# Two-layer decoder: forgetting, differential and memory attention, gated feed-forward, final norm

A Trainium2 kernel in Tile, and a series of changes to it. Each change is traced through the code, then its result is given.

Operands are split into a high F32R part and a low remainder, and each product with a weight block is formed on the tensor engine from three matmuls that accumulate in one of eight PSUM banks, four tags with two slots each. Each layer projects queries, keys and values, runs heads in pairs, and lets `out_proj` add the attention output to the residual kept in `xh` and `xl`. The gate-up product is then built in quads of seven half-size products, and all but the last group of the down projection is added piece by piece into the `res` tile, by feature blocks in layer 0 and by token rows in layer 1. ScalarE makes the high parts and the activations, VectorE most remainders and sums, and DMA queues stream the weights through rotating slots. Data dependencies between tiles and the release of slots order all engines.

## The inputs

The reference program's inputs, by name, type and shape:

~~~text
x: float32 [1, 512, 1024]
mem: float32 [1, 256, 1024]
attn_norm_g: float32 [2, 1024]
mem_norm_g: float32 [2, 1024]
w_mem_kv: float32 [2, 1024, 512]
w_out: float32 [2, 1024, 1024]
ffn_norm_g: float32 [2, 1024]
w_gate_up: float32 [2, 1024, 5632]
w_down: float32 [2, 2816, 1024]
a_w_in: float32 [1, 1024, 2572]
a_b_f: float32 [1, 12]
b_w_in: float32 [1, 1024, 1024]
b_lambda_q1: float32 [1, 64]
b_lambda_k1: float32 [1, 64]
b_lambda_q2: float32 [1, 64]
b_lambda_k2: float32 [1, 64]
b_subln_g: float32 [1, 128]
kv_norm_g: float32 [1024]
w_kv_shared: float32 [1024, 1536]
final_norm_g: float32 [1024]
~~~

## The kernel

This version passes the check below. Parts that the changes do not touch are left out, as marked.

~~~python
import math
from contextlib import ExitStack
import numpy as np
import concourse.bass as bass
import concourse.tile as tile
from concourse import mybir
from concourse._compat import with_exitstack
F32 = mybir.dt.float32
F32R = mybir.dt.float32r
AF = mybir.ActivationFunctionType
ALU = mybir.AluOpType
AX = mybir.AxisListType
PSUM = bass.MemoryType.PSUM
P = 128
S = 512
D = 1024
NKB = D // P
NT = S // P
HD = 64
NMEM = 256
FOX = 768
NFOX = 12
DFF = 2816
NFF = DFF // P
EPS = 1e-6
BIG = 1e30
LAMBDA_INIT = 0.8 - 0.6 * math.exp(-0.3)
# ... lines 28 to 56 left out
):
# ... lines 58 to 60 left out
    def nm(base):
        count[0] += 1
        return f"{base}_{count[0]}"
    cp = ctx.enter_context(tc.tile_pool(name="cp", bufs=1))
    ps = ctx.enter_context(tc.tile_pool(name="ps", bufs=1, space=PSUM))
    tp = ctx.enter_context(tc.tile_pool(name="tp", bufs=1))
    streams, mixes = ExitStack(), ExitStack()
    def open_pool(stack, name, side=None):
        return stack.enter_context(tc.tile_pool(name=name, bufs=1, side=side, reuse_waits="tile"))
    def bank(tag):
        return ps.tile([P, S], F32, tag=tag, name=nm(tag), bufs=2)
    TAGS = ("acc", "y", "sc", "tr")
    turn = [0]
    def any_bank():
        turn[0] += 1
        return bank(TAGS[turn[0] % 4])
    def two_banks(tag):
        return [bank(tag), bank(tag)]
    def tmp(tag, shape=(P, S), dtype=F32, bufs=1):
        return tp.tile(list(shape), dtype, tag=tag, name=nm(tag), bufs=bufs)
    def work():
        return tmp("work", bufs=4)
    def f32(ap):
        return ap.bitcast(F32)
    def behind(engine):
        e = engine.engine
        return tc.issue_after(next(i for i in reversed(nc.cur_bb.bb.instructions) if i.engine == e))
    def exp_ln_tables():
        tc.keep_in_program_order(act.preload_act_table_set("natural_log_exp_and_others"))
    exp_ln_tables()
    onesr, identr = (cp.tile([P, P], F32R, tag=t, name=t) for t in ("ones", "ident"))
# ... lines 92 to 99 left out
    eps = cp.tile([P, 1], F32, tag="eps", name="eps")
    pool.memset(eps, EPS)
    lnk = {}
    for c in (D, P):
        lnk[c] = cp.tile([P, 1], F32, tag=f"lnk{c}", name=f"lnk{c}")
        pool.memset(lnk[c], -0.5 * math.log(2.0 * c))
    xh = cp.tile([P, NKB, S], F32R, tag="xh", name="xh")
    xl = cp.tile([P, NKB, S], F32R, tag="xl", name="xl")
    m0 = ExitStack()
    m0p = m0.enter_context(tc.tile_pool(name="m0", bufs=1))
    kmem = [p_.tile([P, 2, NMEM], F32, tag=f"kmem{l}", name=f"kmem{l}") for l, p_ in ((0, m0p), (1, cp))]
    vmem = [p_.tile([P, 2, NMEM], F32, tag=f"vmem{l}", name=f"vmem{l}") for l, p_ in ((0, m0p), (1, cp))]
    r8 = cp.tile([P, S], F32, tag="r8", name="r8")
    r1 = cp.tile([P, S], F32, tag="r1", name="r1")
    rc = cp.tile([P, NT], F32, tag="rc", name="rc")
    NG = 7 * 8 + 1
    gains = cp.tile([P, NG], F32, tag="gains", name="gains")
    G_ATTN, G_FFN, G_MEM, G_KV, G_SUB = (0, 8), (16, 24), (32, 40), 48, 56
    CK = 2
    CW = CK * 268
    def load(segs, kb0, nk):
        width = sum(n for _, _, n in segs)
        raw = wp.tile([P, CW], F32, tag="raw", name=nm("raw"), bufs=4)
        v = raw[:, : nk * width].rearrange("p (k c) -> p k c", k=nk)
        off = 0
        for w, c0, n in segs:
            sp.dma_start(
                v[:, :, off : off + n],
                w[kb0 * P : (kb0 + nk) * P, c0 : c0 + n].rearrange("(k p) c -> p k c", p=P),
            )
            off += n
        return v
    def split_into(v, hi, lo, kb0, gain):
        nk = v.shape[1]
        if gain is None:
            act.copy(hi, v)
            dve.tensor_sub(lo, v, f32(hi))
        else:
            for k in range(nk):
                g = gains[:, gain + kb0 + k : gain + kb0 + k + 1]
                act.activation(hi[:, k], v[:, k], AF.Copy, scale=g)
                dve.scalar_tensor_tensor(lo[:, k], v[:, k], g, f32(hi[:, k]), op0=ALU.mult, op1=ALU.subtract)
    def chunk(segs, kb0, nk, gain, by_dma=False):
        v = load(segs, kb0, nk)
        width = v.shape[2]
        hi = wp.tile([P, CW], F32R, tag="whi", name=nm("whi"), bufs=5)
        lo = wp.tile([P, CW], F32R, tag="wlo", name=nm("wlo"), bufs=5)
        hi, lo = [t[:, : nk * width].rearrange("p (k c) -> p k c", k=nk) for t in (hi, lo)]
        if by_dma:
            act.activation(lo, v, AF.Copy, scale=-1.0)
            act.copy(hi, v)
            pool.dma_start(lo, v, accum_op=ALU.add)
        else:
            split_into(v, hi, lo, kb0, gain)
        return hi, lo
    def project(segs, gain, ah, al, outs, nkb, n=S, order=None, by_dma=(), plus=None):
        starts = order or list(range(0, nkb, CK))
        if plus is not None:
            for j in range(len(outs)):
                pe.matmul(outs[j], identr, xl[:, plus + j], start=True, stop=False)
        for kb0 in starts:
            nk = min(CK, nkb - kb0)
            hi, lo = chunk(segs, kb0, nk, gain, kb0 in by_dma)
            for k in range(nk):
                kb = kb0 + k
                first, last = kb == starts[0] and plus is None, kb0 == starts[-1] and k == nk - 1
                for j in range(len(outs)):
                    c = slice(j * P, (j + 1) * P)
                    o = outs[j][:, :n]
                    pe.matmul(o, hi[:, k, c], ah[:, kb, :n], start=first, stop=False)
                    pe.matmul(o, lo[:, k, c], ah[:, kb, :n], start=False, stop=False)
                    pe.matmul(o, hi[:, k, c], al[:, kb, :n], start=False, stop=last)
    def project_rows(segs, gain, ah, al, ntile, evac):
        width = sum(n for _, _, n in segs)
        nch = NKB // CK
        chunks = [None] * nch
        for t0 in range(0, ntile, 2):
            outs = [bank(t) for t in (("acc", "acc") if t0 == 0 else ("y", "tr"))]
            order = list(range(nch)) if t0 == 0 else list(range(nch))[::-1]
            for i, ch in enumerate(order):
                if chunks[ch] is None:
                    chunks[ch] = chunk(segs, ch * CK, CK, gain)
                hi, lo = chunks[ch]
                for k in range(CK):
                    kb = ch * CK + k
                    first, last = i == 0 and k == 0, i == nch - 1 and k == CK - 1
                    for t, o in enumerate(outs):
                        c = slice((t0 + t) * P, (t0 + t + 1) * P)
                        o = o[:, :width]
                        pe.matmul(o, ah[:, kb, c], hi[:, k], start=first, stop=False)
                        pe.matmul(o, al[:, kb, c], hi[:, k], start=False, stop=False)
                        pe.matmul(o, ah[:, kb, c], lo[:, k], start=False, stop=last)
            for t, o in enumerate(outs):
                evac(t0 + t, o)
    def split(src, h, l):
        act.copy(h, src)
        dve.tensor_sub(l, src, f32(h))
    def squares(src, acc, first):
        n = src.shape[-1]
        if first:
            act.activation(acc, src, AF.Square)
        else:
            q = work()
            act.activation(q[:, :n], src, AF.Square)
            dve.tensor_add(acc, acc, q[:, :n])
    def rstd(total, n, count_of, dst):
        y, a = work()[:, :n], work()[:, :n]
        act.activation(y, total, AF.Ln, scale=1.0 / count_of, bias=eps)
        act.activation(y, y, AF.Exp, scale=-0.5, bias=lnk[count_of])
        dve.tensor_mul(a, y, y)
        dve.scalar_tensor_tensor(a, total, count_of * EPS, a, op0=ALU.add, op1=ALU.mult)
        dve.scalar_tensor_tensor(dst, a, -1.5, y, op0=ALU.add, op1=ALU.mult)
    def undo_k(count_of):
        return -((2.0 * count_of) ** 0.5)
    def total_of(acc, n, b):
        pe.matmul(b[:, :n], ones, acc, start=True, stop=True)
        return b[:, :n]
    def columns(rb, ntile, dst):
        b = any_bank()
        for t in range(ntile):
            pe.transpose(b[:, t * P : (t + 1) * P], rb[:, t * P : (t + 1) * P], ident)
        dve.tensor_copy(dst, b[:, : ntile * P].rearrange("p (t c) -> p t c", c=P)[:, :, 0])
    def finish_norm(acc, attention, b):
        r = work()
        rstd(total_of(acc, S, b), S, D, r)
        dve.tensor_scalar_mul(r1, r, undo_k(D))
        if attention:
            dve.tensor_scalar_mul(r8, r, undo_k(D) * HD**-0.5)
    wp = open_pool(streams, "wa", "right")
    with tc.tile_pool(name="start", bufs=1) as st:
        memr = st.tile([P, 2, D], F32, tag="memr", name="memr")
        xr = st.tile([P, NT, D], F32, tag="xr", name="xr")
        grow = st.tile([64, P], F32, tag="grow", name="grow")
        gmem = st.tile([16, P], F32, tag="gmem", name="gmem")
        rm = st.tile([P, NMEM], F32, tag="rm", name="rm")
        rmc = st.tile([P, 2], F32, tag="rmc", name="rmc")
        def fetch(rows, src, nt, ne):
            for e in range(ne):
                for t in range(nt):
                    ec = slice(e * (D // ne), (e + 1) * (D // ne))
                    sp.dma_start(rows[:, t, ec], src[0, t * P : (t + 1) * P, ec])
        def transposed(rows, nt, h, l):
            for kb in range(NKB):
                b = any_bank()
                for t in range(nt):
                    pe.transpose(b[:, t * P : (t + 1) * P], rows[:, t, kb * P : (kb + 1) * P], ident)
                split(b[:, : nt * P], h[:, kb], l[:, kb])
        def row_stats(rows, nt, cols):
            ss, r = st.tile([P, nt], F32, tag=f"ss{nt}", name="ss"), st.tile([P, nt], F32, tag=f"r{nt}", name="r")
            for t in range(nt):
                q = st.tile([P, D], F32, tag="sqr", name=nm("sqr"))
# ... lines 251 to 254 left out
            for t in range(nt):
                d = st.tile([P, P], F32, tag="diag", name=nm("diag"), bufs=4)
# ... lines 257 to 265 left out
        mh = st.tile([P, NKB, NMEM], F32R, tag="mh", name="mh")
        ml = st.tile([P, NKB, NMEM], F32R, tag="ml", name="ml")
        transposed(memr, 2, mh, ml)
        def mem_keys(l):
            kb_ = [any_bank(), any_bank()]
            project([(w_mem_kv[l], 0, 256)], G_MEM[l], mh, ml, kb_, NKB, NMEM)
            if l == 0:
                with behind(act):
                    dve.tensor_copy(rm, row_stats(memr, 2, rmc))
            for j in range(2):
                dve.tensor_mul(kmem[l][:, j], kb_[j][:, :NMEM], rm)
        def mem_values(l):
            def evac(t, o):
                dve.tensor_scalar_mul(vmem[l][:, t], o[:, :NMEM], rmc[:, t : t + 1])
            project_rows([(w_mem_kv[l], 256, 256)], G_MEM[l], mh, ml, 2, evac)
# ... lines 281 to 297 left out
    def causal_mask():
        m = tmp("xacc")
        pool.memset(m[:, : S - P], 0.0)
        sp.dma_start(m[:, S - P :], c_mask)
        dve.tensor_scalar_mul(m[:, S - P :], m[:, S - P :], -BIG)
        return m
    def softmax_rows(sb, w, prob, s_col, mask=None):
        nb = tmp("nb", (P, 1), bufs=6)
        if mask is None:
# ... lines 307 to 313 left out
    def prob_tile(pl, qb):
        return pl.tile([P, 2, max(256, (qb + 1) * P)], F32, tag=f"prob{qb}", name=nm("prob"))
    ALL_KEYS = [[(0, 0)], [(1, 0)]]
    CAUSAL = [[(0, 0)], [(1, 1)], [(2, 2), (3, 3)]]
    zero_first = []
    def make_zero_first(pl):
        zero_first[:] = [
            [pl.tile([P, S], F32R, tag=f"z{h}{i}", name=nm("z")) for i in range(2)] for h in range(2)
        ]
        for pair in zero_first:
            for u in pair:
                pool.memset(f32(u[:, :P]), 0.0)
    def turned(pl, groups, probs, h, z, bufs):
        parts = []
        for group in groups:
# ... lines 329 to 338 left out
            else:
                ph, plo = (pl.tile([P, S], F32R, tag=t, name=nm(t), bufs=bufs) for t in ("ph", "pl"))
# ... lines 341 to 351 left out
    class HeadPair:
        def __init__(self, pl, nkb_of, scores, v, yh, yl, bufs=3, mask=None):
            self.bufs, self.mask = bufs, mask
            self.pl, self.nkb_of, self.scores = pl, nkb_of, scores
            self.v, self.yh, self.yl = v, yh, yl
            self.probs, self.parts = {}, {}
            self.y = None
        def rows(self, half):
            for qb in (2 * half, 2 * half + 1):
                w = self.nkb_of(qb) * P
                pr = prob_tile(self.pl, qb)
                sc, rr = tmp("ssum", (P, 2), bufs=3), tmp("rsum", (P, 2), bufs=3)
                for h in range(2):
                    sb = bank("sc")
                    self.scores(h, qb, sb)
                    softmax_rows(sb, w, pr[:, h], sc[:, h : h + 1], self.mask)
                dve.reciprocal(rr, sc)
                for h in range(2):
                    dve.tensor_scalar_mul(pr[:, h, :w], pr[:, h, :w], rr[:, h : h + 1])
                self.probs[qb] = pr
        def turn(self, h):
            groups = CAUSAL if self.nkb_of(0) == 1 else ALL_KEYS
            self.parts[h] = turned(self.pl, groups, self.probs, h, h, self.bufs)
# ... lines 375 to 389 left out
    def shaped(o, like):
        return o if len(like.shape) == 2 else o.rearrange("p (b c) -> p b c", c=P)
    def expand_values(src, dst, nkb):
        s = src.rearrange("p k (h d) -> p k h d", h=2)
        for h in range(2):
            a, b = (slice(0, HD), slice(HD, P)) if h == 0 else (slice(HD, P), slice(0, HD))
            act.copy(dst[:, :nkb, h, a], s[:, :, h])
            dve.tensor_sub(dst[:, :nkb, h, b], s[:, :, h], f32(dst[:, :nkb, h, a]))
    def value_pairs(pl, nkb):
        return [pl.tile([P, nkb, 2, P], F32R, tag=f"vp{i}", name=nm("vp")) for i in range(2)]
    def stacked(h, q, k, n, st, scale=1.0):
        r, o = slice(h * HD, h * HD + HD), slice(HD - h * HD, P - h * HD)
        Q, K1, K2 = st["q1"][h], st["k1"][h], st["k2"][h]
# ... lines 403 to 411 left out
        sp.dma_start(f32(K2[o, :n]), f32(K2[r, :n]))
    def mem_unit(pl, l, p, q, st, pair, yh, yl, bufs=3):
        def operands():
            for h in range(2):
                stacked(h, q[:, p], kmem[l][:, p], NMEM, st)
            expand_values(vmem[l][:, :, p * P : (p + 1) * P], pair, 2)
        def scores(h, qb, sb):
            c = slice(qb * P, qb * P + P)
            o = sb[:, :NMEM]
            pe.matmul(o, st["q1"][h][:, c], st["k1"][h][:, :NMEM], start=True, stop=False)
            pe.matmul(o, st["q1"][h][:, c], st["k2"][h][:, :NMEM], start=False, stop=True)
        return operands, HeadPair(pl, lambda qb: 2, scores, pair, yh, yl, bufs)
    def run_units(units, todo):
        def made(i):
            if callable(units[i]):
                units[i] = units[i]()
            return units[i]
        made(0)[0]()
        before = None
        for i in range(len(units)):
            unit = made(i)[1]
            unit.rows(0)
            if before:
                before.mix(0)
            unit.rows(1)
            for f in todo.get(i, []):
                f()
            if before:
                before.mix(1)
            if i + 1 < len(units):
                made(i + 1)[0]()
            unit.turn(0)
# ... lines 444 to 446 left out
        before.mix(1)
    H = S // 2
    NP = NKB // 2
    FORMS = {"a11": 0, "a12": 1, "s1": 2, "a22": 3, "s2": 4, "s3": 5, "s4": 6}
    class Quarters:
        def __init__(self, pl):
            self.sh = pl.tile([P, NP, 3 * H], F32R, tag="sh", name=nm("sh"))
            self.sl = pl.tile([P, NP, 3 * H], F32R, tag="sl", name=nm("sl"))
            self.x = pl.tile([P, 4 * D], F32, tag="res", name=nm("res"))
        def block(self, kb):
            return self.x[:, kb * S : (kb + 1) * S]
        def rows(self):
            return self.x.rearrange("p (t d) -> p t d", t=NT)
        def operand(self, form, e):
            i = FORMS[form]
            if i < 4:
                c = slice((i % 2) * H, (i % 2) * H + H)
                return xh[:, 2 * e + i // 2, c], xl[:, 2 * e + i // 2, c]
            c = slice((i - 4) * H, (i - 3) * H)
            return self.sh[:, e, c], self.sl[:, e, c]
        def make(self, e, xg, sm):
            a11, a12, a21, a22 = xg[:, 0, :H], xg[:, 1, :H], xg[:, 0, H:], xg[:, 1, H:]
            s2, s3, s4 = (sm[:, i * H : (i + 1) * H] for i in range(3))
            split(xg[:, :, :H], *(t[:, 2 * e].rearrange("p (a c) -> p a c", a=2) for t in (xh, xl)))
            dve.tensor_sub(s3, a11, a21)
            dve.tensor_sub(a21, a21, a22)
            dve.tensor_sub(s2, a21, a11)
            dve.tensor_add(s4, a12, s2)
            split(xg[:, :, H:], *(t[:, 2 * e + 1].rearrange("p (a c) -> p a c", a=2) for t in (xh, xl)))
            split(sm, self.sh[:, e], self.sl[:, e])
    class Scratch:
        def __init__(self, pl):
            self.pl, self.n = pl, 0
        def half(self, tag):
            return self.pl.tile([P, 2 * H], F32, tag=tag, name=nm(tag))
        def full(self, tag):
            return self.pl.tile([P, 2, S], F32, tag=tag, name=nm(tag))
        def next_half(self):
            self.n += 1
            return self.half(("p1", "u2", "u3")[self.n % 3])
    def out_proj(l, yh, yl, order, qs, sc, ahead):
        acc = tmp("xacc")
        late, xg = [], None
        for o in range(4):
            bs = two_banks(("acc", "sc", "y", "tr")[o])
            if o == 3:
                ahead()
            project([(w_out[l], o * 256, 256)], None, yh, yl, bs, NKB, order=order, by_dma=(0, 4), plus=2 * o)
            for f in late:
                f()
            late = []
            for j in range(2):
                kb = 2 * o + j
                xn = qs.block(kb) if l == 0 else sc.next_half()
                dve.tensor_add(xn, bs[j], f32(xh[:, kb]))
                if j == 0:
                    xg = sc.full("g")
                g = gains[:, G_FFN[l] + kb : G_FFN[l] + kb + 1]
                act.activation(xg[:, j], xn, AF.Copy, scale=g)
                if l == 0:
                    squares(xn, acc, kb == 0)
                else:
                    late.append(lambda kb=kb, xn=xn: turn_rows(kb, xn, qs.rows()))
            qs.make(o, xg, sc.full("u").rearrange("p a c -> p (a c)")[:, : 3 * H])
        return acc, late
    def turn_rows(kb, xn, rows):
        b = bank("tr")
        for t in range(NT):
            pe.transpose(b[:, t * P : (t + 1) * P], xn[:, t * P : (t + 1) * P], ident)
        act.copy(rows[:, :, kb * P : (kb + 1) * P], b.rearrange("p (t c) -> p t c", c=P))
    def row_squares(rows, ss, half):
        for t in range(NT):
            q = work()
            act.activation(q, rows[:, t, half * S : half * S + S], AF.Square, accum_out=ss[:, half, t : t + 1])
    def norm_of_rows(ss):
        r = tmp("nrm", (P, NT))
        dve.tensor_add(ss[:, 0], ss[:, 0], ss[:, 1])
        rstd(ss[:, 0], NT, D, r)
        dve.tensor_scalar_mul(r, r, undo_k(D))
        d = work().rearrange("p (t c) -> p t c", c=P)
        b = bank("tr")
        for t in range(NT):
            dve.tensor_scalar_mul(d[:, t], ident, r[:, t : t + 1])
            pe.matmul(b[:, t * P : (t + 1) * P], ones, d[:, t], start=True, stop=True)
        act.copy(r1, b)
    wa = a_w_in[0]
    my = open_pool(mixes, "ya", "right")
    yh = my.tile([P, NKB, S], F32R, tag="yh", name="yh_a")
    yl = my.tile([P, NKB, S], F32R, tag="yl", name="yl_a")
    with tc.tile_pool(name="pa", bufs=1, reuse_waits="tile") as pl:
        mask = causal_mask()
        make_zero_first(pl)
        v = pl.tile([P, 6, S], F32, tag="v", name="v")
        crow = pl.tile([NFOX, 2, S], F32R, tag="crow", name="crow")
        st = {}
        for t in ("q1", "q2", "k1", "k2"):
            st[t] = [pl.tile([P, S], F32R, tag=f"{t}{h}", name=f"{t}{h}") for h in range(2)]
# ... lines 544 to 547 left out
        vsets = value_pairs(pl, NT)
        def value_group(grp, extra=None):
            def evac(t, o):
                act.activation(
# ... lines 552 to 562 left out
        def gates():
            bfb = pl.tile([P, NFOX], F32, tag="bfb", name="bfb")
            sp.dma_start(bfb, a_b_f.partition_broadcast(P))
            tri = pl.tile([P, S], F32, tag="tri", name="tri")
            sp.dma_start(tri, c_tri)
            z = pl.tile([P, NT, NFOX], F32, tag="z", name="z")
            logf = work().rearrange("p (t c) -> p t c", c=P)
            pool.memset(logf, 0.0)
            def gate_logits(t, o):
                dve.scalar_tensor_tensor(z[:, t], o, rc[:, t : t + 1], bfb, op0=ALU.mult, op1=ALU.add)
            value_group(0, gate_logits)
            zf = z.rearrange("p t h -> p (t h)")
            u, w2, q2, pp = (pl.tile([P, NT * NFOX], F32, tag=f"ls{i}", name=nm("ls")) for i in range(4))
# ... lines 576 to 599 left out
        with tc.tile_pool(name="pa2", bufs=1, reuse_waits="tile") as pq:
            qk = {}
            def fox_project(p):
                bs = [bank("acc"), bank("acc")]
                project([(wa, p * P, P), (wa, FOX + p * P, P)], G_ATTN[0], xh, xl, bs, NKB)
                t = qk[p] = pq.tile([P, 2, S], F32, tag="qk", name=nm("qk"), bufs=2)
                dve.tensor_mul(t[:, 0], bs[0], r8)
                dve.tensor_mul(t[:, 1], bs[1], r1)
            def mem_project():
                bs = [bank("acc"), bank("acc")]
                project([(wa, 3 * FOX + NFOX, 256)], G_ATTN[0], xh, xl, bs, NKB)
                t = qk["mem"] = pq.tile([P, 2, S], F32, tag="qkm", name=nm("qk"))
                for j in range(2):
                    dve.tensor_mul(t[:, j], bs[j], r8)
# ... lines 614 to 630 left out
                def scores(h, qb, sb):
                    c = slice(qb * P, qb * P + P)
                    w = max(256, (qb + 1) * P)
                    o = sb[:, :w]
                    pe.matmul(o, st["q1"][h][:, c], st["k1"][h][:, :w], start=True, stop=False)
                    pe.matmul(o, st["q2"][h][:, c], st["k2"][h][:, :w], start=False, stop=True)
                return operands, HeadPair(pq, lambda qb: qb + 1, scores, vsets[p % 2], yh[:, p], yl[:, p], mask=mask)
            fox = [fox_unit(p) for p in range(6)]
            def mem_late(p):
                return lambda: mem_unit(pq, 0, p, qk["mem"], st, vsets[p], yh[:, 6 + p], yl[:, 6 + p])
# ... lines 641 to 653 left out
    class Ring:
        NEAR = {"raw": 4, "fhi": 3, "flo": 3}
        def __init__(self, near):
            self.near, self.far, self.n, self.m = near, None, 0, 0
        def slot(self, tag, i, dtype):
            return (self.near if i < self.NEAR[tag] else self.far).tile([P, 4 * 2 * P], dtype, tag=f"{tag}{i}", name=nm(tag))
        def load(self, src, plus=None, shape=(P, 4, 2 * P)):
            t = self.slot("raw", self.n % 7, F32)
            self.n += 1
# ... lines 663 to 669 left out
        def parts(self, v):
            n = v.shape[1] * v.shape[2]
            hi, lo = (self.slot(t, self.m % 4, F32R) for t in ("fhi", "flo"))
            self.m += 1
            hi, lo = [t[:, :n].rearrange("p (k c) -> p k c", k=v.shape[1]) for t in (hi, lo)]
            split(v, hi, lo)
            return hi, lo
    class Weights:
        def __init__(self, l, q):
            wg = w_gate_up[l].rearrange("(e two p) c -> two p e c", two=2, p=P)
            gc, uc = slice(q * 256, q * 256 + 256), slice(DFF + q * 256, DFF + q * 256 + 256)
            self.b11, self.b12 = wg[0][:, :, gc], wg[0][:, :, uc]
            self.b21, self.b22 = wg[1][:, :, gc], wg[1][:, :, uc]
    class FirstThree(Weights):
        def __init__(self, l, ring):
            super().__init__(l, 0)
            self.raw11, self.raw21, self.raw22 = (ring.load(t) for t in (self.b11, self.b21, self.b22))
            self.t3 = ring.load(self.b12, self.b22)
            self.w11, self.w21, self.w22 = (ring.parts(t) for t in (self.raw11, self.raw21, self.raw22))
    def ffn(l, acc, last, qs, late, ring, sc, pl, ahead):
        raw, parts = ring.load, ring.parts
        wd = w_down[l].rearrange("(j p) c -> p j c", p=P)
        def product(b, form, w, es=range(NP)):
            hi, lo = w
            for u in range(2):
                o = b[:, u * H : (u + 1) * H]
                uc = slice(u * P, (u + 1) * P)
                for e in es:
                    ah, al = qs.operand(form, e)
                    pe.matmul(o, hi[:, e, uc], ah, start=u == 0 and e == 0, stop=False)
                    pe.matmul(o, lo[:, e, uc], ah, start=False, stop=False)
                    pe.matmul(o, hi[:, e, uc], al, start=False, stop=u == 1 and e == NP - 1)
        def halves(t):
            return t.rearrange("p (u c) -> p u c", u=2)
        gated = {}
        if last:
            ss = tmp("ss", (P, 2, NT))
            row_squares(qs.rows(), ss, 0)
        def first_quad(w):
            bp1, bp2, bp3 = bank("acc"), bank("sc"), bank("y")
            for es in (range(NP - 1), range(NP - 1, NP)):
                product(bp1, "a11", w.w11, es)
                product(bp2, "a12", w.w21, es)
                product(bp3, "s4", w.w22, es)
            t1 = raw(w.b12, w.b11)
            wt3 = parts(w.t3)
            with behind(pe):
                if last:
                    for f in late:
                        f()
                    row_squares(qs.rows(), ss, 1)
                else:
                    finish_norm(acc, False, bank("tr"))
            p1, u2, u3 = sc.half("p1"), sc.half("u2"), sc.half("u3")
            g, u = sc.full("g"), sc.full("u")
            g1, g2, v1, v2 = g[:, :, :H], g[:, :, H:], u[:, :, :H], u[:, :, H:]
            act.copy(p1, bp1)
            dve.tensor_add(w.raw11, w.raw11, w.t3)
            wt2 = parts(w.raw11)
            dve.tensor_add(g1, halves(bp2), halves(p1))
            act.copy(v1, halves(bp3))
            bp7 = bank("acc")
            product(bp7, "s3", wt3)
            dve.tensor_add(w.raw21, w.raw21, w.raw11)
            wt4 = parts(w.raw21)
            bp6 = bank("sc")
            product(bp6, "s2", wt2)
            dve.tensor_add(u2, bp6, p1)
            dve.tensor_add(u3, bp7, u2)
            dve.tensor_sub(v1, v1, halves(u2))
            bp4 = bank("y")
            product(bp4, "a22", wt4)
            if last:
                with behind(pe):
                    norm_of_rows(ss)
            dve.tensor_add(g2, halves(bp4), halves(u3))
            activate(g)
            bp5 = bank("acc")
            product(bp5, "s1", parts(t1))
            dve.tensor_add(v1, halves(bp5), v1)
            dve.tensor_sub(v2, halves(bp5), halves(u3))
            gate(0, u, g)
        def activate(g):
            rr = r1.unsqueeze(1).to_broadcast([P, 2, S])
            dve.tensor_mul(g, g, rr)
            act.activation(g, g, AF.Silu)
            dve.tensor_mul(g, g, rr)
        def gate(q, u, g):
            dve.tensor_mul(u, u, g)
            ah, al = (pl.tile([P, 2, S], F32R, tag=t, name=nm(t), bufs=4) for t in ("ah", "al"))
            split(u, ah, al)
            gated[q] = ah, al
        def quad(q, down):
            w = Weights(l, q)
            d = [next(down, None) for _ in range(4)]
            def fill(i):
                if d[i]:
                    d[i]()
# ... lines 768 to 791 left out
            product(bp4, "a22", parts(b11))
            dve.tensor_add(g2, halves(bp4), halves(u3))
            bp2 = bank("sc")
            product(bp2, "a12", parts(b21))
            dve.tensor_add(g1, halves(bp2), halves(p1))
            activate(g)
            fill(2)
            bp3 = bank(("acc", "y")[q % 2])
            product(bp3, "s4", parts(b22))
            dve.tensor_add(v1, halves(bp3), v1)
            fill(3)
            gate(q, u, g)
        GROUPS = [(0,), (1, 2), (3, 4), (5, 6), (7, 8), (9, 10)]
        def blocks_of(group):
            return [(h[:, i], l_[:, i]) for q in group for h, l_ in (gated[q],) for i in range(2)]
        def down_blocks(group):
            k0, nk = 2 * group[0], 2 * len(group)
            w = {}
            def piece(i):
                a = blocks_of(group)
                c = i // 2
                if i % 2 == 0:
                    w[c] = parts(raw(wd[:, k0 : k0 + nk, c * 256 : c * 256 + 256], shape=(P, nk, 256)))
                hi, lo = w[c]
                b = bank("tr")
                if last:
                    for t in (2 * (i % 2), 2 * (i % 2) + 1):
                        tc_, o = slice(t * P, (t + 1) * P), b[:, (t % 2) * H : (t % 2) * H + H]
                        for k, (h, l_) in enumerate(a):
                            pe.matmul(o, h[:, tc_], hi[:, k], start=t % 2 == 0 and k == 0, stop=False)
                            pe.matmul(o, l_[:, tc_], hi[:, k], start=False, stop=False)
                            pe.matmul(o, h[:, tc_], lo[:, k], start=False, stop=t % 2 == 1 and k == nk - 1)
                    t0 = 2 * (i % 2)
                    dst = qs.rows()[:, t0 : t0 + 2, c * 256 : c * 256 + 256]
                    dve.tensor_add(dst, halves(b), dst)
                    return
                oc = slice((i % 2) * P, (i % 2) * P + P)
                for k, (h, l_) in enumerate(a):
                    pe.matmul(b, hi[:, k, oc], h, start=k == 0, stop=False)
                    pe.matmul(b, lo[:, k, oc], h, start=False, stop=False)
                    pe.matmul(b, hi[:, k, oc], l_, start=False, stop=k == nk - 1)
                if group != GROUPS[-1]:
                    dve.tensor_add(qs.block(i), b, qs.block(i))
                else:
                    xn = work()
                    dve.tensor_add(xn, b, qs.block(i))
                    split(xn, xh[:, i], xl[:, i])
                    squares(xn, nacc, i == 0)
            return [lambda i=i: piece(i) for i in range(8)]
        def all_down():
            for group in GROUPS[:-1]:
                yield from down_blocks(group)
# ... lines 844 to 849 left out
        exp_ln_tables()
        if not last:
            nacc = tmp("xacc")
            for f in down_blocks(GROUPS[-1]):
                f()
            return nacc
        k0 = 2 * GROUPS[-1][0]
        w = [[parts(raw(wd[:, k0 + k : k0 + k + 2, e * 512 : e * 512 + 512], shape=(P, 2, 512))) for k in (0, 2)] for e in range(2)]
        final(w, blocks_of(GROUPS[-1]), qs.rows(), ring, sc)
    def final(w, a, xtok, ring, sc):
        fg = ring.near.tile([P, D], F32, tag="raw0", name="fgain")
        sp.dma_start(fg, final_norm_g.partition_broadcast(P))
        bs = [any_bank() for _ in range(2 * NT)]
        for t in range(NT):
            xo = sc.full("gu"[t % 2]).rearrange("p k c -> p (k c)")
            s2, rv, ry, ra = (tmp(f"fs{i}", (P, 4), bufs=2) for i in range(4))
            pieces = 4 if t == NT - 1 else 2
            n = D // pieces
            cols = [slice(i * n, i * n + n) for i in range(pieces)]
            for e in range(2):
                o = bs[2 * t + e]
                for k, (h, l_) in enumerate(a):
                    hi, lo = (p_[:, k % 2] for p_ in w[e][k // 2])
                    c = slice(t * P, (t + 1) * P)
                    pe.matmul(o, h[:, c], hi, start=k == 0, stop=False)
                    pe.matmul(o, l_[:, c], hi, start=False, stop=False)
                    pe.matmul(o, h[:, c], lo, start=False, stop=k == len(a) - 1)
                for i, c in enumerate(cols):
                    if c.start // 512 == e:
                        dve.tensor_add(xo[:, c], o[:, c.start - e * 512 : c.stop - e * 512], xtok[:, t, c])
                        q = work()[:, :n]
                        act.activation(q, xo[:, c], AF.Square, accum_out=s2[:, i : i + 1])
            rv, ry, ra = rv[:, :1], ry[:, :1], ra[:, :1]
            dve.tensor_reduce(rv, s2[:, :pieces], axis=AX.X, op=ALU.add)
            act.activation(ry, rv, AF.Ln, scale=1.0 / D, bias=eps)
            dve.tensor_scalar(rv, rv, 1.0 / D, EPS, op0=ALU.mult, op1=ALU.add)
            act.activation(ry, ry, AF.Exp, scale=-0.5)
            for c in cols:
                dve.tensor_mul(xo[:, c], xo[:, c], fg[:, c])
            dve.tensor_mul(ra, ry, ry)
            dve.scalar_tensor_tensor(ra, ra, -0.5, rv, op0=ALU.mult, op1=ALU.mult)
            dve.scalar_tensor_tensor(ra, ra, 1.5, ry, op0=ALU.add, op1=ALU.mult)
            for i, c in enumerate(cols):
                if i % 2 == 0:
                    act.activation(xo[:, c], xo[:, c], AF.Copy, scale=ra)
                else:
                    dve.tensor_scalar_mul(xo[:, c], xo[:, c], ra)
                if c.stop % 512 == 0:
                    c = slice(c.stop - 512, c.stop)
                    sp.dma_start(out[0, t * P : (t + 1) * P, c], xo[:, c])
    def output_and_ffn(l, yh, yl, last):
        nonlocal wp
        with ExitStack() as fs:
            qs = Quarters(open_pool(fs, f"q{l}"))
            sc = Scratch(open_pool(fs, f"s{l}"))
            ring = Ring(open_pool(fs, f"n{l}"))
            ahead = []
            acc, late = out_proj(
                l, yh, yl, [6, 0, 2, 4], qs, sc, lambda: ahead.append(FirstThree(l, ring))
            )
            mixes.close()
            streams.close()
            ring.far = open_pool(fs, f"f{l}", "right")
            acc = ffn(l, acc, last, qs, late, ring, sc, open_pool(fs, f"a{l}"), ahead)
        if not last:
            wp = open_pool(streams, "wb", "right")
        return acc
    acc = output_and_ffn(0, yh, yl, False)
    wb = b_w_in[0]
    my = open_pool(mixes, "yb", "right")
    yh = my.tile([P, NKB, S], F32R, tag="yh", name="yh_b")
    yl = my.tile([P, NKB, S], F32R, tag="yl", name="yl_b")
    with tc.tile_pool(name="pb", bufs=1, reuse_waits="tile") as pl:
        mb = [bank("acc"), bank("acc")]
        project([(wb, FOX, 256)], G_ATTN[1], xh, xl, mb, NKB)
        with behind(pe):
            finish_norm(acc, True, bank("sc"))
        qb0 = [bank("y"), bank("tr")]
        project([(wb, 0, 256)], G_ATTN[1], xh, xl, qb0, NKB)
        columns(r1, NT, rc)
        mq = pl.tile([P, 2, S], F32, tag="qkm", name="mq")
# ... lines 931 to 934 left out
        rope = pl.tile([P, 2, S], F32, tag="rope", name="rope")
# ... lines 936 to 943 left out
        ls = pl.tile([P, 2], F32, tag="ls", name="ls")
        dve.tensor_reduce(ls, lp, axis=AX.X, op=ALU.add)
        act.activation(ls, ls, AF.Exp)
        nlam = pl.tile([P, 1], F32, tag="nlam", name="nlam")
        dve.tensor_sub(nlam, ls[:, 1:2], ls[:, 0:1])
        dve.tensor_scalar_add(nlam, nlam, -LAMBDA_INIT)
        gsub = pl.tile([P, 1], F32, tag="gsub", name="gsub")
        dve.tensor_scalar_mul(gsub, gains[:, G_SUB : G_SUB + 1], (1.0 - LAMBDA_INIT) * undo_k(P))
        vh = pl.tile([P, NT, FOX], F32R, tag="vh", name="vh")
        vl = pl.tile([P, NT, FOX], F32R, tag="vl", name="vl")
        st = {}
        for t in ("q1", "k1", "k2"):
            st[t] = [pl.tile([P, S], F32R, tag=f"{t}{h}", name=f"b{t}{h}") for h in range(2)]
        vsets = value_pairs(pl, 2)
        qk = {}
        def rotate(b, dst):
            t, sw = work(), work()
            act.copy(t, b)
            for g in range(4):
                sp.dma_start(sw[g * 32 : g * 32 + 32], t[(g ^ 1) * 32 : (g ^ 1) * 32 + 32])
            pool.tensor_mul(sw, sw, rope[:, 1])
            dve.tensor_mul(dst, t, rope[:, 0])
            dve.tensor_add(dst, dst, sw)
        def rotated_project(key, w, c0, gain, bs=None):
            if bs is None:
                bs = [bank("acc"), bank("tr")]
                project([(w, c0, 256)], gain, xh, xl, bs, NKB)
            t = qk[key] = pl.tile([P, 2, S], F32, tag="qk", name=nm("qk"), bufs=3)
            for j in range(2):
                rotate(bs[j], t[:, j])
        def diff_q(o, bs=None):
            rotated_project(("q", o), wb, o * 256, G_ATTN[1], bs)
        def diff_k(o):
            rotated_project(("k", o), w_kv_shared, o * 256, G_KV)
        def value_group(grp):
            gc = slice(grp * 256, grp * 256 + 256)
            def evac(t, o):
                g = rc[:, t : t + 1]
                act.activation(vh[:, t, gc], o[:, :256], AF.Copy, scale=g)
                dve.scalar_tensor_tensor(
                    vl[:, t, gc], o[:, :256], g, f32(vh[:, t, gc]), op0=ALU.mult, op1=ALU.subtract
                )
            project_rows([(w_kv_shared, FOX + grp * 256, 256)], G_KV, xh, xl, NT, evac)
        class DiffHead:
            def __init__(self, hd):
                self.hd, self.probs, self.parts = hd, {}, {}
            def operands(self):
                q, k = qk["q", self.hd // 2][:, self.hd % 2], qk["k", self.hd // 2][:, self.hd % 2]
                for h in range(2):
                    stacked(h, q, k, S, st, HD**-0.5)
            def rows(self, half):
                for qb in (2 * half, 2 * half + 1):
                    c = slice(qb * P, qb * P + P)
                    w = (qb + 1) * P
                    wn = max(256, w)
                    pr = prob_tile(pl, qb)
                    sc, rr = tmp("ssum", (P, 2), bufs=3), tmp("rsum", (P, 2), bufs=3)
                    for h in range(2):
                        sb = bank("sc")
                        pe.matmul(sb[:, :wn], st["q1"][h][:, c], st["k1"][h][:, :wn], start=True, stop=False)
                        pe.matmul(sb[:, :wn], st["q1"][h][:, c], st["k2"][h][:, :wn], start=False, stop=True)
                        softmax_rows(sb, w, pr[:, h], sc[:, h : h + 1], mask)
                    dve.reciprocal(rr, sc)
                    dve.tensor_mul(rr[:, 1:2], rr[:, 1:2], nlam)
                    act.activation(pr[:, 1, :w], pr[:, 1, :w], AF.Copy, scale=rr[:, 1:2])
                    dve.scalar_tensor_tensor(
                        pr[:, 0, :w], pr[:, 0, :w], rr[:, 0:1], pr[:, 1, :w], op0=ALU.mult, op1=ALU.add
                    )
                    self.probs[qb] = pr
            def turn(self, h):
                if h == 0:
                    self.parts = turned(pl, CAUSAL, self.probs, 0, self.hd % 2, 2)
            def mix(self, h):
# ... lines 1017 to 1025 left out
                sq = pl.tile([P, S], F32, tag="bsq", name=nm("bsq"))
                act.activation(sq, o, AF.Square)
                sh, sl = (pl.tile([P, S], F32R, tag=t, name=nm(t), bufs=2) for t in ("ph", "pl"))
# ... lines 1029 to 1041 left out
        def mem_late(p):
            return lambda: mem_unit(pl, 1, p, mq, st, vsets[p], yh[:, 6 + p], yl[:, 6 + p], 2)
# ... lines 1044 to 1068 left out
_INS = [
# ... lines 1070 to 1073 left out
_OUTS = [((1, 512, 1024), "float32")]
def kernel(**inputs):
# ... lines 1076 to 1080 left out
    for name, a in given.items():
        a = np.ascontiguousarray(a)
        arrays[f"in_{name}_dram"] = a
        args.append(
            nc.dram_tensor(f"in_{name}_dram", a.shape, mybir.dt.from_np(a.dtype), kind="ExternalInput").ap()
        )
    for i, (shape, dtype) in enumerate(_OUTS):
        dt = mybir.dt.from_np(np.dtype(dtype))
        args.append(nc.dram_tensor(f"out_{i}_dram", shape, dt, kind="ExternalOutput").ap())
# ... lines 1090 to 1094 left out
~~~

## The check

Each version is built for the chip and then run in the instruction-level simulator with its race detector on. The run must end, and the outputs must be finite and agree with the reference within bounds. A version can fail by a data race (a PSUM bank conflict among them), a semaphore race, a deadlock, NaN or inf, wrong values, a read of memory that it has not written, or a refusal by the build. The simulator fills memory that was never written with NaN and refuses most reads of bytes that still belong to an earlier tile. Tile gives a tile its slot at its first write; tiles of one tag take their slots in the order in which the code first writes them, while other ready work may be reordered; a deadlock over slots is found when the kernel is built.

## Change 1, to the kernel above

~~~diff
--- before.py
+++ after.py
@@ -162,7 +162,7 @@
             hi, lo = chunk(segs, kb0, nk, gain, kb0 in by_dma)
             for k in range(nk):
                 kb = kb0 + k
-                first, last = kb == starts[0] and plus is None, kb0 == starts[-1] and k == nk - 1
+                first, last = kb == starts[0], kb0 == starts[-1] and k == nk - 1
                 for j in range(len(outs)):
                     c = slice(j * P, (j + 1) * P)
                     o = outs[j][:, :n]
@@ -491,7 +491,7 @@
             bs = two_banks(("acc", "sc", "y", "tr")[o])
             if o == 3:
                 ahead()
-            project([(w_out[l], o * 256, 256)], None, yh, yl, bs, NKB, order=order, by_dma=(0, 4), plus=2 * o)
+            project([(w_out[l], o * 256, 256)], None, yh, yl, bs, NKB, order=order, by_dma=(0, 4))
             for f in late:
                 f()
             late = []
@@ -499,6 +499,7 @@
                 kb = 2 * o + j
                 xn = qs.block(kb) if l == 0 else sc.next_half()
                 dve.tensor_add(xn, bs[j], f32(xh[:, kb]))
+                dve.tensor_add(xn, xn, f32(xl[:, kb]))
                 if j == 0:
                     xg = sc.full("g")
                 g = gains[:, G_FFN[l] + kb : G_FFN[l] + kb + 1]
~~~

The change drops the identity matmul that put the `xl` residual into the `out_proj` banks and adds `xl[:, kb]` with a second `dve.tensor_add` after the bank is read. Two things are to be checked: whether the first matmul into each bank of `bs` is the one that carries `start=True`, and whether `xl[:, kb]` still holds the residual's low part when that add reads it.

`output_and_ffn` passes the order `[6, 0, 2, 4]`, so `starts[0]` is 6. `first` is now `kb == starts[0]`, which is true only at `kb0 = 6`, `k = 0`; at `k = 1` the block is 7. For each `j` three matmuls follow, and only `hi` with `ah` carries `start=first`. Its output `outs[j][:, :n]` is [128, 512] F32, 2 KiB per partition, a whole bank. The Trainium skill, page "PSUM — Partial Sum Buffer", says that such a matmul clears the bank's written bits and overwrites. Each bank of `bs` therefore opens fresh, and its other 23 matmuls add.

VectorE reads `f32(xl[:, kb])` for `kb = 2 * o + j`. The line that overwrites `xl` here is `qs.make(o, ...)`, whose splits write blocks `2 * e` and `2 * e + 1` with `e = o`, the same two. It stands after the loop over `j`, so both adds come before it as tracked reads. Rounds 0 to 2 write blocks 0 to 5 only, and `project` reads `yh` and `yl`. Both residual parts reach `xn` before `act.activation(xg[:, j], xn, AF.Copy, scale=g)` reads it.

Verdict: it passes the check.

Result: the version passed the check.

## Change 2, on top of change 1

~~~diff
--- before.py
+++ after.py
@@ -152,11 +152,8 @@
         else:
             split_into(v, hi, lo, kb0, gain)
         return hi, lo
-    def project(segs, gain, ah, al, outs, nkb, n=S, order=None, by_dma=(), plus=None):
+    def project(segs, gain, ah, al, outs, nkb, n=S, order=None, by_dma=()):
         starts = order or list(range(0, nkb, CK))
-        if plus is not None:
-            for j in range(len(outs)):
-                pe.matmul(outs[j], identr, xl[:, plus + j], start=True, stop=False)
         for kb0 in starts:
             nk = min(CK, nkb - kb0)
             hi, lo = chunk(segs, kb0, nk, gain, kb0 in by_dma)
@@ -714,13 +711,6 @@
                 product(bp3, "s4", w.w22, es)
             t1 = raw(w.b12, w.b11)
             wt3 = parts(w.t3)
-            with behind(pe):
-                if last:
-                    for f in late:
-                        f()
-                    row_squares(qs.rows(), ss, 1)
-                else:
-                    finish_norm(acc, False, bank("tr"))
             p1, u2, u3 = sc.half("p1"), sc.half("u2"), sc.half("u3")
             g, u = sc.full("g"), sc.full("u")
             g1, g2, v1, v2 = g[:, :, :H], g[:, :, H:], u[:, :, :H], u[:, :, H:]
@@ -729,6 +719,9 @@
             wt2 = parts(w.raw11)
             dve.tensor_add(g1, halves(bp2), halves(p1))
             act.copy(v1, halves(bp3))
+            acc = tmp("xacc")
+            for i in range(NKB):
+                squares(qs.block(i), acc, i == 0)
             bp7 = bank("acc")
             product(bp7, "s3", wt3)
             dve.tensor_add(w.raw21, w.raw21, w.raw11)
~~~

The change removes the unused `plus` parameter, takes the block with `late`, `row_squares` and `finish_norm` out of `first_quad`, and sums squares of `qs.block(i)` into a new `acc` there. Two things are to be checked: whether `r1` holds this layer's normalisation factor when `activate` reads it, and whether every part of `ss` and `qs.rows()` that is read in the last layer has been written.

The removed block held `finish_norm(acc, False, bank("tr"))`, which wrote `r1` in layer 0. `r1` now still holds the factor that `fox_project` multiplied by, and the new `acc` is handed to nothing. `activate` scales by a stale factor. That is written memory, so it would show only in finished outputs.

In the last layer `ss` is [128, 2, 4]. `row_squares(qs.rows(), ss, 0)` fills `ss[:, 0]`; the call with 1 is gone, and no other printed line fills `ss[:, 1]`. `norm_of_rows(ss)` still begins with `dve.tensor_add(ss[:, 0], ss[:, 0], ss[:, 1])`, which reads four columns without a writer.

The last two `late` calls, blocks 6 and 7, are gone too, so columns 768 to 1023 of each row are unwritten when `squares` takes `qs.block(1)`. Nothing reads the `acc` that those squares are summed into. The `ss` add needs only the four ACT accumulations traced ahead of the first product, and `behind(pe)` holds back PE instructions alone. The VectorE add is ready early and is not ordered behind the squares, so its read of `ss[:, 1]` can be the first that is refused.

Verdict: it reads memory that it has not written, or goes out of bounds.

Result: the version read memory that it had not written, or went out of bounds.

~~~text
RuntimeError: Attempt to read data for sbuf tensor ss_1851_9796 (id: 1451) accessed memory that's uninitialized
~~~

## Change 3, on top of change 1

This one passes the check and is taken as given; a later change starts from it.

~~~diff
--- before.py
+++ after.py
@@ -152,11 +152,8 @@
         else:
             split_into(v, hi, lo, kb0, gain)
         return hi, lo
-    def project(segs, gain, ah, al, outs, nkb, n=S, order=None, by_dma=(), plus=None):
+    def project(segs, gain, ah, al, outs, nkb, n=S, order=None, by_dma=()):
         starts = order or list(range(0, nkb, CK))
-        if plus is not None:
-            for j in range(len(outs)):
-                pe.matmul(outs[j], identr, xl[:, plus + j], start=True, stop=False)
         for kb0 in starts:
             nk = min(CK, nkb - kb0)
             hi, lo = chunk(segs, kb0, nk, gain, kb0 in by_dma)
~~~

## Change 4, to the kernel above

~~~diff
--- before.py
+++ after.py
@@ -814,17 +814,6 @@
                     w[c] = parts(raw(wd[:, k0 : k0 + nk, c * 256 : c * 256 + 256], shape=(P, nk, 256)))
                 hi, lo = w[c]
                 b = bank("tr")
-                if last:
-                    for t in (2 * (i % 2), 2 * (i % 2) + 1):
-                        tc_, o = slice(t * P, (t + 1) * P), b[:, (t % 2) * H : (t % 2) * H + H]
-                        for k, (h, l_) in enumerate(a):
-                            pe.matmul(o, h[:, tc_], hi[:, k], start=t % 2 == 0 and k == 0, stop=False)
-                            pe.matmul(o, l_[:, tc_], hi[:, k], start=False, stop=False)
-                            pe.matmul(o, h[:, tc_], lo[:, k], start=False, stop=t % 2 == 1 and k == nk - 1)
-                    t0 = 2 * (i % 2)
-                    dst = qs.rows()[:, t0 : t0 + 2, c * 256 : c * 256 + 256]
-                    dve.tensor_add(dst, halves(b), dst)
-                    return
                 oc = slice((i % 2) * P, (i % 2) * P + P)
                 for k, (h, l_) in enumerate(a):
                     pe.matmul(b, hi[:, k, oc], h, start=k == 0, stop=False)
~~~

The change removes the `if last:` branch of `piece`, so that both layers use the same matmuls and the same add into `qs.block(i)`. Two things are to be checked: whether the sums added into `qs.block(i)` have the layout in which `final` reads `xtok`, and whether the code that uses `nacc` runs only where `nacc` has been assigned.

In the last layer `turn_rows(kb, xn, qs.rows())` transposes each block, so row view element `[p, t, d]` holds token `128t + p`, feature `d`. `final` reads it that way as `xtok[:, t, c]`. The matmul that is left is `pe.matmul(b, hi[:, k, oc], h, start=k == 0, stop=False)`. By the Trainium skill, page "TensorE: Matmul & The Clock Gate", this is `lhsT.T @ rhs`, so `b[p, s]` is feature `128i + p` of token `s`.

`qs.block(i)` is columns `512i` to `512i + 511`, which the row view sees as tile `i // 2`, features from `512 * (i % 2)`. Piece 2 thus adds feature `256 + p` of token `s` into the cell of token `128 + p`, feature `s`. Every group of `GROUPS[:-1]` does this, 18 of the 22 blocks of `DFF`.

In `piece`, `nacc` is used only for `GROUPS[-1]`. `all_down` stops before that group, and `down_blocks(GROUPS[-1])` stands under `if not last:` after `nacc = tmp("xacc")`, so that place holds. Shapes match and every byte was written: the run ends with finite sums in the wrong cells.

Verdict: it gives wrong values.

Result: the version gave wrong values.

~~~text
output 0 (1, 512, 1024): relative error 2.046e-01 (under 2e-2 is asked for); farthest at (0, 303, 713): -35.15515899658203 for -13.152609825134277
~~~

## Change 5, on top of change 3

~~~diff
--- before.py
+++ after.py
@@ -857,28 +857,26 @@
     def final(w, a, xtok, ring, sc):
         fg = ring.near.tile([P, D], F32, tag="raw0", name="fgain")
         sp.dma_start(fg, final_norm_g.partition_broadcast(P))
-        bs = [any_bank() for _ in range(2 * NT)]
         for t in range(NT):
             xo = sc.full("gu"[t % 2]).rearrange("p k c -> p (k c)")
             s2, rv, ry, ra = (tmp(f"fs{i}", (P, 4), bufs=2) for i in range(4))
-            pieces = 4 if t == NT - 1 else 2
-            n = D // pieces
-            cols = [slice(i * n, i * n + n) for i in range(pieces)]
-            for e in range(2):
-                o = bs[2 * t + e]
+            cols = [slice(0, 512), slice(512, D)]
+            if t == NT - 1:
+                cols[1:] = slice(512, 768), slice(768, D)
+            for i, c in enumerate(cols):
+                n = c.stop - c.start
+                wc = slice(c.start % 512, c.start % 512 + n)
+                o = any_bank()[:, :n]
                 for k, (h, l_) in enumerate(a):
-                    hi, lo = (p_[:, k % 2] for p_ in w[e][k // 2])
-                    c = slice(t * P, (t + 1) * P)
-                    pe.matmul(o, h[:, c], hi, start=k == 0, stop=False)
-                    pe.matmul(o, l_[:, c], hi, start=False, stop=False)
-                    pe.matmul(o, h[:, c], lo, start=False, stop=k == len(a) - 1)
-                for i, c in enumerate(cols):
-                    if c.start // 512 == e:
-                        dve.tensor_add(xo[:, c], o[:, c.start - e * 512 : c.stop - e * 512], xtok[:, t, c])
-                        q = work()[:, :n]
-                        act.activation(q, xo[:, c], AF.Square, accum_out=s2[:, i : i + 1])
+                    hi, lo = (p_[:, k % 2, wc] for p_ in w[c.start // 512][k // 2])
+                    tc_ = slice(t * P, (t + 1) * P)
+                    pe.matmul(o, h[:, tc_], hi, start=k == 0, stop=False)
+                    pe.matmul(o, l_[:, tc_], hi, start=False, stop=False)
+                    pe.matmul(o, h[:, tc_], lo, start=False, stop=k == len(a) - 1)
+                dve.tensor_add(xo[:, c], o, xtok[:, t, c])
+                act.activation(work()[:, :n], xo[:, c], AF.Square, accum_out=s2[:, i : i + 1])
             rv, ry, ra = rv[:, :1], ry[:, :1], ra[:, :1]
-            dve.tensor_reduce(rv, s2[:, :pieces], axis=AX.X, op=ALU.add)
+            dve.tensor_reduce(rv, s2[:, : len(cols)], axis=AX.X, op=ALU.add)
             act.activation(ry, rv, AF.Ln, scale=1.0 / D, bias=eps)
             dve.tensor_scalar(rv, rv, 1.0 / D, EPS, op0=ALU.mult, op1=ALU.add)
             act.activation(ry, ry, AF.Exp, scale=-0.5)
@@ -887,14 +885,10 @@
             dve.tensor_mul(ra, ry, ry)
             dve.scalar_tensor_tensor(ra, ra, -0.5, rv, op0=ALU.mult, op1=ALU.mult)
             dve.scalar_tensor_tensor(ra, ra, 1.5, ry, op0=ALU.add, op1=ALU.mult)
-            for i, c in enumerate(cols):
-                if i % 2 == 0:
-                    act.activation(xo[:, c], xo[:, c], AF.Copy, scale=ra)
-                else:
-                    dve.tensor_scalar_mul(xo[:, c], xo[:, c], ra)
-                if c.stop % 512 == 0:
-                    c = slice(c.stop - 512, c.stop)
-                    sp.dma_start(out[0, t * P : (t + 1) * P, c], xo[:, c])
+            dve.tensor_scalar_mul(xo[:, :512], xo[:, :512], ra)
+            sp.dma_start(out[0, t * P : (t + 1) * P, :512], xo[:, :512])
+            act.activation(xo[:, 512:], xo[:, 512:], AF.Copy, scale=ra)
+            act.dma_start(out[0, t * P : (t + 1) * P, 512:], xo[:, 512:])
     def output_and_ffn(l, yh, yl, last):
         nonlocal wp
         with ExitStack() as fs:
~~~

The change makes `final` take one bank per column piece, splits the last token tile into three pieces, and sends each tile's second output half from the `act` queue. Two things are to be checked: whether the ninth bank from `any_bank` is written only after its slot's earlier sums have been read, and whether `wc` selects the weight columns that belong to `xo[:, c]`.

`bank` gives four tags two slots each, eight banks. `final` now calls `any_bank` twice for `t` = 0, 1, 2 and three times for `t` = 3, nine calls in all. The tags go round in turn, so calls 1, 5 and 9 share one tag, and the ninth needs a slot that call 1 or call 5 has released. Their only reader is `dve.tensor_add(xo[:, c], o, xtok[:, t, c])`, at `t` = 0 and `t` = 2, traced ahead of the ninth's matmuls. Those adds need nothing from `t` = 3, so the wait closes no circle.

`w[e]` holds output columns `512e` to `512e + 511`. Pieces 0:512 and 512:1024 give `wc` 0:512 in `w[0]` and `w[1]`; 512:768 gives 0:256 and 768:1024 gives 256:512, both in `w[1]`. `s2` is reduced over exactly the `len(cols)` columns written. The two stores cover all 1024 columns, each after its scaling. A plain DMA may start from ACT, by the Trainium skill, page "DMA: Bandwidth & Descriptors".

Verdict: it passes the check.

Result: the version passed the check.

## Change 6, on top of change 1

~~~diff
--- before.py
+++ after.py
@@ -162,7 +162,7 @@
             hi, lo = chunk(segs, kb0, nk, gain, kb0 in by_dma)
             for k in range(nk):
                 kb = kb0 + k
-                first, last = kb == starts[0], kb0 == starts[-1] and k == nk - 1
+                first, last = kb == starts[0] and plus is None, kb0 == starts[-1] and k == nk - 1
                 for j in range(len(outs)):
                     c = slice(j * P, (j + 1) * P)
                     o = outs[j][:, :n]
@@ -860,28 +860,26 @@
     def final(w, a, xtok, ring, sc):
         fg = ring.near.tile([P, D], F32, tag="raw0", name="fgain")
         sp.dma_start(fg, final_norm_g.partition_broadcast(P))
-        bs = [any_bank() for _ in range(2 * NT)]
         for t in range(NT):
             xo = sc.full("gu"[t % 2]).rearrange("p k c -> p (k c)")
             s2, rv, ry, ra = (tmp(f"fs{i}", (P, 4), bufs=2) for i in range(4))
-            pieces = 4 if t == NT - 1 else 2
-            n = D // pieces
-            cols = [slice(i * n, i * n + n) for i in range(pieces)]
-            for e in range(2):
-                o = bs[2 * t + e]
+            cols = [slice(0, 512), slice(512, D)]
+            if t == NT - 1:
+                cols[1:] = slice(512, 768), slice(768, D)
+            for i, c in enumerate(cols):
+                n = c.stop - c.start
+                wc = slice(c.start % 512, c.start % 512 + n)
+                o = any_bank()[:, :n]
                 for k, (h, l_) in enumerate(a):
-                    hi, lo = (p_[:, k % 2] for p_ in w[e][k // 2])
-                    c = slice(t * P, (t + 1) * P)
-                    pe.matmul(o, h[:, c], hi, start=k == 0, stop=False)
-                    pe.matmul(o, l_[:, c], hi, start=False, stop=False)
-                    pe.matmul(o, h[:, c], lo, start=False, stop=k == len(a) - 1)
-                for i, c in enumerate(cols):
-                    if c.start // 512 == e:
-                        dve.tensor_add(xo[:, c], o[:, c.start - e * 512 : c.stop - e * 512], xtok[:, t, c])
-                        q = work()[:, :n]
-                        act.activation(q, xo[:, c], AF.Square, accum_out=s2[:, i : i + 1])
+                    hi, lo = (p_[:, k % 2, wc] for p_ in w[c.start // 512][k // 2])
+                    tc_ = slice(t * P, (t + 1) * P)
+                    pe.matmul(o, h[:, tc_], hi, start=k == 0, stop=False)
+                    pe.matmul(o, l_[:, tc_], hi, start=False, stop=False)
+                    pe.matmul(o, h[:, tc_], lo, start=False, stop=k == len(a) - 1)
+                dve.tensor_add(xo[:, c], o, xtok[:, t, c])
+                act.activation(work()[:, :n], xo[:, c], AF.Square, accum_out=s2[:, i : i + 1])
             rv, ry, ra = rv[:, :1], ry[:, :1], ra[:, :1]
-            dve.tensor_reduce(rv, s2[:, :pieces], axis=AX.X, op=ALU.add)
+            dve.tensor_reduce(rv, s2[:, : len(cols)], axis=AX.X, op=ALU.add)
             act.activation(ry, rv, AF.Ln, scale=1.0 / D, bias=eps)
             dve.tensor_scalar(rv, rv, 1.0 / D, EPS, op0=ALU.mult, op1=ALU.add)
             act.activation(ry, ry, AF.Exp, scale=-0.5)
@@ -890,14 +888,10 @@
             dve.tensor_mul(ra, ry, ry)
             dve.scalar_tensor_tensor(ra, ra, -0.5, rv, op0=ALU.mult, op1=ALU.mult)
             dve.scalar_tensor_tensor(ra, ra, 1.5, ry, op0=ALU.add, op1=ALU.mult)
-            for i, c in enumerate(cols):
-                if i % 2 == 0:
-                    act.activation(xo[:, c], xo[:, c], AF.Copy, scale=ra)
-                else:
-                    dve.tensor_scalar_mul(xo[:, c], xo[:, c], ra)
-                if c.stop % 512 == 0:
-                    c = slice(c.stop - 512, c.stop)
-                    sp.dma_start(out[0, t * P : (t + 1) * P, c], xo[:, c])
+            dve.tensor_scalar_mul(xo[:, :512], xo[:, :512], ra)
+            sp.dma_start(out[0, t * P : (t + 1) * P, :512], xo[:, :512])
+            act.activation(xo[:, 512:], xo[:, 512:], AF.Copy, scale=ra)
+            act.dma_start(out[0, t * P : (t + 1) * P, 512:], xo[:, 512:])
     def output_and_ffn(l, yh, yl, last):
         nonlocal wp
         with ExitStack() as fs:
~~~

The change puts `plus is None` back into `first` in `project`, and makes `final` take one bank per column piece, with three pieces for the last token tile and second halves stored from `act`. Two things are to be checked: whether every `project` call opens its banks with `start=True`, and whether each bank from `any_bank` is reused only after its earlier sums have been read.

In the version it starts from, `out_proj` calls `project` with `by_dma=(0, 4)` and no `plus`, and no other printed call names it. `plus` is then `None`, the added condition is true, and `first` reduces to `kb == starts[0]`: block 6 for `order`, block 0 for the default range. Only `k = 0` of the first chunk has that block, and there each `outs[j]` gets `start=True` on `hi` with `ah`. The matmuls with `identr` are never emitted, so no partial sum precedes that start.

In `final` each piece takes its own bank, with 4 blocks times 3 matmuls into it and one `dve.tensor_add(xo[:, c], o, xtok[:, t, c])` out of it. Two pieces for three tiles and three for the last make nine banks over four tags of two slots. One tag comes a third time, for piece 768:1024 of `t` = 3; its earlier tiles belong to `t` = 0 and `t` = 2, whose adds are traced first and free the slots. Pieces 512:768 and 768:1024 lie in separate banks, so neither start clears the other, and `wc` gives them 0:256 and 256:512 of `w[1]`.

Verdict: it passes the check.

Result: the version passed the check.
